# A change to a kernel

A Trainium2 kernel in Tile for eight cores. Each change is traced through the code before it is run; then its result is given, and at the end why.

## The inputs

From the reference program:

~~~python
D_MODEL = 1024
BATCH = 1
SEQ = 2048
DEPTH = 1
HEAD_DIM = 64
RET_WIDTH = D_MODEL // 4
RET_HEADS = RET_WIDTH // HEAD_DIM
RET_CHUNK = 128
CONV_WIDTH = D_MODEL // 4
CONV_K = 3
NSA_WIDTH = D_MODEL // 2
NSA_HEADS = NSA_WIDTH // HEAD_DIM
NSA_KV_GROUPS = 2
NSA_HPG = NSA_HEADS // NSA_KV_GROUPS
NSA_KV_WIDTH = NSA_KV_GROUPS * HEAD_DIM
CMP_LEN = 32
CMP_STRIDE = 16
SLC_LEN = 64
SLC_TOPK = 8
SLC_QBLOCK = 32
WIN_LEN = 256
WIN_QBLOCK = 128
MIX_WIDTH = RET_WIDTH + CONV_WIDTH + NSA_WIDTH
D_FF = 4 * D_MODEL
XPOS_BASE = 10000.0
EPS = 1e-6
NEG_INF = -1e30
FORCE_BONUS = 1e4
IN_WIDTHS = (RET_WIDTH,) * 4 + (CONV_WIDTH,) * 3 + (NSA_WIDTH,) + (NSA_KV_WIDTH,) * 6 + (3 * NSA_HEADS,)
IN_WIDTH = sum(IN_WIDTHS)
kernel_name = 'hybrid_retnet_shortconv_nsa_block'
_drawn_inputs = setup_float32
def setup_float32(seed: int = 0) -> dict:
    key = jax.random.key(0)
    ks = jax.random.split(key, 18)
    f32 = jnp.float32
    def nrm(k, shape, scale):
        return jax.random.normal(k, shape, f32) * scale
    return {
        'x': nrm(ks[0], (BATCH, SEQ, D_MODEL), 1.0),
        'norm_mix': 1.0 + nrm(ks[1], (DEPTH, D_MODEL), 0.05),
        'w_in': nrm(ks[2], (DEPTH, D_MODEL, IN_WIDTH), D_MODEL ** -0.5),
        'conv_w': nrm(ks[3], (DEPTH, CONV_K, CONV_WIDTH), CONV_K ** -0.5),
        'nsa_q_norm': 1.0 + nrm(ks[4], (DEPTH, HEAD_DIM), 0.05),
        'nsa_k_norm': 1.0 + nrm(ks[5], (DEPTH, HEAD_DIM), 0.05),
        'cmp_pe_k': nrm(ks[6], (DEPTH, CMP_LEN, HEAD_DIM), 0.1),
        'cmp_w1_k': nrm(ks[7], (DEPTH, CMP_LEN * HEAD_DIM, HEAD_DIM), (CMP_LEN * HEAD_DIM) ** -0.5),
        'cmp_w2_k': nrm(ks[8], (DEPTH, HEAD_DIM, HEAD_DIM), HEAD_DIM ** -0.5),
        'cmp_pe_v': nrm(ks[9], (DEPTH, CMP_LEN, HEAD_DIM), 0.1),
        'cmp_w1_v': nrm(ks[10], (DEPTH, CMP_LEN * HEAD_DIM, HEAD_DIM), (CMP_LEN * HEAD_DIM) ** -0.5),
        'cmp_w2_v': nrm(ks[11], (DEPTH, HEAD_DIM, HEAD_DIM), HEAD_DIM ** -0.5),
        'w_out': nrm(ks[12], (DEPTH, MIX_WIDTH, D_MODEL), MIX_WIDTH ** -0.5),
        'norm_mlp': 1.0 + nrm(ks[13], (DEPTH, D_MODEL), 0.05),
        'w_up': nrm(ks[14], (DEPTH, D_MODEL, D_FF), D_MODEL ** -0.5),
        'w_down': nrm(ks[15], (DEPTH, D_FF, D_MODEL), D_FF ** -0.5),
    }
def setup_float32(seed=0):
    import zlib
    import numpy as np
    out = dict(_drawn_inputs(seed))
    spreads = {}
    factors = {'nsa_q_norm': 8.0, 'nsa_k_norm': 8.0, 'cmp_pe_k': 8.0, 'cmp_pe_v': 3.375}
    for name, (base, spread) in spreads.items():
        noise = np.random.default_rng([zlib.crc32(name.encode()), seed]).standard_normal(out[name].shape)
        drawn = base * np.exp(spread * noise) if base else spread * noise
        out[name] = jnp.asarray(drawn.astype(out[name].dtype))
    for name, factor in factors.items():
        out[name] = (out[name] * factor).astype(out[name].dtype)
    return out
def setup_inputs():
    return {k: jnp.asarray(v).astype(jnp.bfloat16) for k, v in setup_float32(0).items()}
~~~

## The kernel

This version passes the check below. Parts that the changes do not touch are left out, as marked.

~~~python
import numpy as np
import ml_dtypes
import concourse.bass as bass
import concourse.tile as tile
from concourse import mybir
F32 = mybir.dt.float32
BF = mybir.dt.bfloat16
FH = mybir.dt.float16
ALU = mybir.AluOpType
AF = mybir.ActivationFunctionType
AX = mybir.AxisListType
P = 128
EPS = 1e-6
NEG = -60000.0
GROUPS = [list(range(8))]
# ... lines 16 to 88 left out
def kernel(tc, ins, outs):
    nc = tc.nc
    V, S, G, T, SY = nc.vector, nc.scalar, nc.gpsimd, nc.tensor, nc.sync
    pid = nc.partition_id()
# ... lines 93 to 97 left out
    def rs_a(pool, ss, n, shape, newton=True):
        ln = pool.tile(list(shape), F32, name="rs_ln", tag="rs_ln%d" % shape[1])
        ms = pool.tile(list(shape), F32, name="rs_ms", tag="rs_ms%d" % shape[1])
        V.tensor_scalar(out=ms[:], in0=ss, scalar1=1.0 / n, scalar2=EPS, op0=ALU.mult, op1=ALU.add)
        S.activation(out=ln[:], in_=ms[:], func=AF.Ln)
        S.activation(out=ln[:], in_=ln[:], func=AF.Exp, scale=-0.5)
# ... lines 104 to 107 left out
        V.tensor_tensor(out=y2[:], in0=y[:], in1=y[:], op=ALU.mult)
        V.tensor_tensor(out=y2[:], in0=y2[:], in1=ms[:], op=ALU.mult)
        V.tensor_scalar(out=y2[:], in0=y2[:], scalar1=-0.5, scalar2=1.5, op0=ALU.mult, op1=ALU.add)
        V.tensor_tensor(out=out, in0=y[:], in1=y2[:], op=ALU.mult)
    with tc.sbuf_pool(name="cst", bufs=1) as cst, \
# ... lines 113 to 120 left out
        attp = att.__enter__()
        win = tc.sbuf_pool(name="win", bufs=1, side="right")
# ... lines 123 to 133 left out
        S.dma_start(out=idb[:], in_=tab["idb"][:, :])
        S.dma_start(out=gT[:], in_=ins["norm_mix"][0].rearrange("(k p) -> p k", p=P))
        SY.dma_start(out=xb[:, 0, :], in_=xd[bass.ds(offs[0], 128), :])
        SY.dma_start(out=xb[:, 1, :], in_=xd[bass.ds(offs[1], 128), :])
        SY.dma_start(out=wA[:], in_=wv[:, :, 2304:2560])
        S.dma_start(out=id32[:], in_=tab["id32"][:, :])
        SY.dma_start(out=xh[0:2, :], in_=xd[bass.ds(1918 - pid * 128, 2), :])
        SY.dma_start(out=xh[2:4, :], in_=xd[bass.ds((pid * 128 + 2046) % 2048, 2), :])
        SY.dma_start(out=wQ[:], in_=wv[:, :, 1792:2304])
        w1all = winp.tile([P, 2, 32, P], BF, name="w1all", tag="w1wc")
        pe_n = winp.tile([32, 2, 128], BF, name="pe_n")
        for i, nm in enumerate(("k", "v")):
            SY.dma_start(out=w1all[0:64, i, :, 0:64], in_=ins["cmp_w1_" + nm][0].rearrange("(p d) e -> d p e", d=64))
            for c in range(2):
                SY.dma_start(out=pe_n[:, i, c * 64:c * 64 + 64], in_=ins["cmp_pe_" + nm][0])
            G.memset(w1all[0:64, i, :, 64:128], 0.0)
            G.memset(w1all[64:128, i, :, 0:64], 0.0)
        w2b = attp.tile([P, 2, P], BF, name="w2b")
        w2f = attp.tile([P, 2, P], F32, name="w2f")
        V.memset(w2b[:], 0.0)
        hmask = winp.tile([P, 1], F32, name="hmask")
        SY.dma_start(out=wB[:], in_=wv[:, :, 2560:3096])
        id16 = cst.tile([P, P], FH, name="id16")
        SY.dma_start(out=id16[:], in_=tab["id16"][:, :])
        gq = attp.tile([64, 2], BF, name="gq")
        SY.dma_start(out=gq[:, 0:1], in_=ins["nsa_q_norm"].rearrange("a d -> d a"))
        SY.dma_start(out=gq[:, 1:2], in_=ins["nsa_k_norm"].rearrange("a d -> d a"))
        SY.dma_start(out=hmask[:], in_=tab["hmask"][bass.ds(pid * 128, 128), :])
        SY.dma_start(out=wR[:, :, 0:512], in_=wv[:, :, 256:768])
        xpos = winp.tile([P, 2, 2, 8, 32], F32, name="xpos")
        selt = attp.tile([P, 2, 64], F32, name="selt")
        cmpm = attp.tile([P, 2, 128], FH, name="cmpm")
        for s in range(2):
            SY.dma_start(out=xpos[:, s].rearrange("p a h d -> p (a h d)"), in_=tab["xpos"][bass.ds(offs[s], 128), :])
        SY.dma_start(out=wR[:, :, 512:768], in_=wv[:, :, 0:256])
        SY.dma_start(out=wR[:, :, 768:1024], in_=wv[:, :, 768:1024])
        for i, nm in enumerate(("k", "v")):
            for c in range(2):
                SY.dma_start(out=w2b[c * 64:c * 64 + 64, i, c * 64:c * 64 + 64], in_=ins["cmp_w2_" + nm][0])
        for s in range(2):
            SY.dma_start(out=cmpm[:, s, :], in_=tab["cmpm"][bass.ds(offs[s], 128), :])
        KSR = attp.tile([97, 16, 2, 128], FH, name="KSR")
        KSO = attp.tile([97, 2, 2, 128], FH, name="KSO")
        KWR = attp.tile([64, 12, 512], FH, name="KWR", tag="kwr")
        KWO = attp.tile([97, 2, 2, 128], FH, name="KWO")
        KWG = attp.tile([97, 2, 2, 2, 128], FH, name="KWG")
        VSO = attp.tile([P, 2, 2, 65], BF, name="VSO")
        VWO = attp.tile([P, 2, 2, 65], BF, name="VWO")
        VSR = attp.tile([P, 16, 2, 65], BF, name="VSR")
        VWR = attp.tile([P, 12, 260], BF, name="VWR", tag="vwr")
        VWG = attp.tile([P, 2, 2, 130], BF, name="VWG")
        STO = attp.tile([P, 256], BF, name="STO")
        STR = attp.tile([P, 8, 256], BF, name="STR")
        ABO = attp.tile([P, 64], F32, name="ABO")
# ... lines 188 to 194 stand in the diff
        SY.dma_start(out=KWGf[64:97, :], in_=tab["pen"][bass.ds(pid * 33, 33), :])
        SY.dma_start(out=QWf[64:96], in_=tab["qaug"][:, :])
        wmask = cst.tile([P, 384], FH, name="wmask")
        SY.dma_start(out=wmask[:], in_=tab["wmask"][:, :])
        m01 = cst.tile([P, P], F32, name="m01")
        SY.dma_start(out=m01[:], in_=tab["m01"][:, :])
        gdec = attp.tile([P, 2], F32, name="gdec")
        SY.dma_start(out=gdec[:], in_=tab["gdec"][:, :])
        cw = attp.tile([P, 2, 3], F32, name="cw")
        cwb = attp.tile([P, 2, 3], BF, name="cwb")
        for i in range(2):
            SY.dma_start(out=cwb[:, i, :], in_=ins["conv_w"][0][:, i * 128:(i + 1) * 128].rearrange("k c -> c k"))
        SY.dma_start(out=KSO[64:97].rearrange("p a b c -> p (a b c)"), in_=tab["kaug"][:, :])
        SY.dma_start(out=KSR[64:97].rearrange("p r g c -> p (r g c)"), in_=tab["eind"][:, :])
        for s in range(2):
            SY.dma_start(out=selt[:, s, :], in_=tab["sel"][bass.ds(offs[s], 128), :])
        mxb = attp.tile([P, 2, 11], F32, name="mxb")
        SY.dma_start(out=mxb[:].rearrange("p a b -> p (a b)"), in_=tab["mxb"][bass.ds(pid * 128, 128), :])
        vmask = attp.tile([P, 7, 2], F32, name="vmask")
        SY.dma_start(out=vmask[:].rearrange("p a b -> p (a b)"), in_=tab["vmask"][bass.ds(pid * 128, 128), :])
        gmT = cst.tile([P, 8], BF, name="gmT")
        SY.dma_start(out=gmT[:], in_=ins["norm_mlp"][0].rearrange("(k p) -> p k", p=P))
        mixT = cst.tile([P, 8, 256], BF, name="mixT")
        G.memset(KWR[:, 0:2, :], 0.0)
        G.memset(VWR[:, 0:2, :], 0.0)
        G.memset(VSO[:, :, :, 64:65], 1.0)
        G.memset(VWO[:, :, :, 64:65], 1.0)
        cctx = tc.collective(replica_groups=GROUPS, sems=6,
                             shared_outs=[ABR[:], KSR[0:64], VSR[:], KWR[:, 2:10, :], VWR[:, 2:10, :], STR[:]])
        cc = cctx.__enter__()
        sAB, sKS, sVS, sKW, sVW, sST = cc.sems
        def send(out, in_, sem, pat="R p f -> S p R f"):
            return cc.remote_dma_broadcast_einops(out, in_, remote_sem=sem, repeat=pat)
        def recv(sem, inc, out):
            cc.wait_inc(sem, inc, acquire=[out])
        ET = mybir.EngineType
        man = tc.manual_schedule(engines={ET.PE, ET.Pool, ET.DVE, ET.Activation})
        man.__enter__()
        ones = winp.tile([P, P], F32, name="ones")
        hTh = winp.tile([P, 8, 260], FH, name="hTh")
        hTl = winp.tile([P, 8, 256], FH, name="hTl")
# ... lines 236 to 243 left out
        for s in range(2):
            for hf in range(2):
                pt = PM(BF)
# ... lines 247 to 257 left out
        S.activation(out=sqj[0:4], in_=xh[:], func=AF.Square, accum_out=ss3[0:4, 2:3])
# ... lines 259 to 265 left out
        V.tensor_scalar(out=dg[0:4, 256:260], in0=id32[0:4, 0:4], scalar1=rs3[0:4, 2:3], scalar2=None, op0=ALU.mult)
# ... lines 267 to 273 left out
        prs = PM()
# ... lines 275 to 277 left out
        S.copy(out=rsb[:], in_=prs[:, 0:260])
        def proj(pp, w, c0, n, s, part=0, of=1):
# ... lines 280 to 285 left out
        V.tensor_tensor(out=kc32[:], in0=pk[:, 0:256], in1=rsb[:, 0:256], op=ALU.mult)
        S.copy(out=kcE[:, 0, 0:256], in_=kc32[:])
        V.tensor_tensor(out=vcE[:, 0:256], in0=pk[:, 512:768], in1=rsb[:, 0:256], op=ALU.mult)
        V.tensor_tensor(out=kcE[:, 1, 0:256], in0=kc32[:], in1=kcE[:, 0, 0:256], op=ALU.subtract)
# ... lines 290 to 295 left out
        S.copy(out=kcE[:, 0, 256:288], in_=ppe[:, 0:32])
        S.copy(out=vcE[:, 256:288], in_=ppe[:, 32:64])
# ... lines 298 to 314 left out
        V.tensor_copy(out=abl[:], in_=pv4[:, :, 1, :])
        V.tensor_tensor(out=abs_[:, 0:2, :], in0=pv4[:, :, 0, :], in1=abl[:], op=ALU.add)
        V.tensor_copy(out=abs_[:, 2:4, :], in_=pab[:, 72:108].rearrange("c (b h) -> c b h", b=2))
        V.tensor_copy(out=ABO[:].rearrange("p (a h) -> p a h", a=4), in_=abs_[:, :, 0:16])
        incAB = send(ABR[:], ABO[:], sAB)
        recv(sAB, incAB, ABR[:])
        wk = tc.sbuf_pool(name="wk", bufs=1)
# ... lines 322 to 331 left out
        V.tensor_tensor(out=hTh[:, :, 256:260], in0=pth[:, 0:32].rearrange("p (k t) -> p k t", k=8),
                        in1=gT[:].unsqueeze(2).broadcast_to([P, 8, 4]), op=ALU.mult)
# ... lines 334 to 344 left out
        gcol = attp.tile([64, 1], F32, name="gcol")
        V.tensor_scalar(out=gcol[:], in0=gq[:, 0:1], scalar1=0.125, scalar2=None, op0=ALU.mult)
        V.tensor_tensor(out=gcol[:], in0=gcol[:], in1=gq[:, 1:2], op=ALU.mult)
        rs2b = winp.tile([P, 260], F32, name="rs2b", tag="dg")
        V.tensor_tensor(out=rs2b[:], in0=rsb[:], in1=rsb[:], op=ALU.mult)
        V.tensor_scalar(out=rs2b[:, 258:260], in0=rs2b[:, 258:260], scalar1=hmask[:], scalar2=None, op0=ALU.mult)
# ... lines 351 to 358 left out
        V.tensor_scalar(out=ce[:], in0=cT[:], scalar1=-80.0, scalar2=None, op0=ALU.max)
        def sigm(t):
            S.activation(out=t, in_=t, func=AF.Exp, scale=-1.0)
            S.activation(out=t, in_=t, func=AF.Ln, bias=ones[:, 0:1])
            S.activation(out=t, in_=t, func=AF.Exp, scale=-1.0)
        sigm(ce[:])
        V.tensor_copy(out=w2f[:], in_=w2b[:])
        rq = winp.tile([P, 16], F32, name="rq")
        rs_b(winp, rq[:], stq)
        V.tensor_tensor(out=cT[:], in0=cT[:], in1=ce[:], op=ALU.mult)
        V.tensor_tensor(out=zq[:].rearrange("p s h d -> p (s h) d"), in0=zq[:].rearrange("p s h d -> p (s h) d"),
                        in1=rq[:].unsqueeze(2).broadcast_to([P, 16, 64]), op=ALU.mult)
        kn = winp.tile([P, 2, 4, 64], FH, name="kn", tag="kn")
# ... lines 372 to 374 left out
        def b_ev(s, pp):
            pv = pp.rearrange("p (a b c) -> p a b c", a=2, b=2)
            rs = rs3[:, s:s + 1]
            S.activation(out=sqk[:, s].rearrange("p (a g) d -> p a (g d)", a=2), in_=pv[:, :, 0, :], func=AF.Square, scale=rs)
            S.activation(out=zk[:, s].rearrange("p (a g) d -> p a (g d)", a=2), in_=pv[:, :, 0, :], func=AF.Copy, scale=rs)
            for a, vo in enumerate((VSO, VWO)):
                S.activation(out=vo[:, s, :, 0:64], in_=pv[:, a, 1, :].rearrange("p (g d) -> p g d", g=2), func=AF.Copy, scale=rs)
            V.reduce_sum(out=ssk[:, s * 4:s * 4 + 4], in_=sqk[:, s], axis=AX.X)
# ... lines 383 to 386 left out
        gts = attp.tile([P, 2, 24], F32, name="gts")
# ... lines 388 to 391 left out
        def k_out(s):
            pt = PM(FH)
            for i in range(4):
                T.transpose(pt[0:64, i * 128:(i + 1) * 128], kn[:, s, i, :], id16[:])
            S.copy(out=KWO[0:64, s].rearrange("p g k -> p (g k)"), in_=pt[0:64, 256:512])
            V.tensor_copy(out=KSO[0:64, s].rearrange("p g k -> p (g k)"), in_=pt[0:64, 0:256])
        def q_out(s):
            for g in range(2):
# ... lines 400 to 407 stand in the diff
        sg = attp.tile([P, 2, 256], F32, name="sg")
        def ret_mm(s, pr_, hf):
            proj(pr_[:, hf * 512:hf * 512 + 512], wR, hf * 512, 512, s)
        zzs, zgs = {}, {}
        def ret_e1(s, pr_):
            rs = rs3[:, s:s + 1]
            zz = winp.tile([P, 8, 64], F32, name="zz", bufs=4, tag="z2k")
            zzs[s] = zz
            S.activation(out=zz[:, 4:8, :].rearrange("p h d -> p (h d)"), in_=pr_[:, 0:256], func=AF.Copy, scale=rs)
            S.activation(out=zv[:, s, :], in_=pr_[:, 256:512], func=AF.Copy, scale=rs)
            S.activation(out=zz[:, 0:4, :].rearrange("p h d -> p (h d)"), in_=pr_[:, 512:768], func=AF.Copy, scale=rs)
            S.activation(out=sg[:, s, :], in_=pr_[:, 768:1024], func=AF.Copy, scale=rs)
        def ret_e2(s):
            zr = zzs[s][:].rearrange("p h (d two) -> p h d two", two=2)
            ko = kq[:, s].rearrange("p h (d two) -> p h d two", two=2)
            ca, sa = xpos[:, s, 0], xpos[:, s, 1]
            tt = winp.tile([P, 4, 8, 32], F32, name="tt", tag="wA")
            t1, t2, t3, t4 = (tt[:, i] for i in range(4))
            zgs[s] = winp.tile([P, 256], F32, name="zg", tag="kc32")
            G.tensor_scalar(out=zgs[s][:], in0=sg[:, s, :], scalar1=-80.0, scalar2=None, op0=ALU.max)
            G.tensor_tensor(out=t3, in0=zr[:, :, :, 1], in1=ca, op=ALU.mult)
            G.tensor_tensor(out=t4, in0=zr[:, :, :, 0], in1=sa, op=ALU.mult)
            G.tensor_tensor(out=ko[:, :, :, 1], in0=t3, in1=t4, op=ALU.add)
            V.tensor_tensor(out=t1, in0=zr[:, :, :, 0], in1=ca, op=ALU.mult)
            V.tensor_tensor(out=t2, in0=zr[:, :, :, 1], in1=sa, op=ALU.mult)
            V.tensor_tensor(out=ko[:, :, :, 0], in0=t1, in1=t2, op=ALU.subtract)
        def ret_e3(s):
            sigm(zgs[s][:])
            G.tensor_tensor(out=sg[:, s, :], in0=sg[:, s, :], in1=zgs[s][:], op=ALU.mult)
        qkT = attp.tile([P, 2, 4, 128], BF, name="qkT")
        scT = attp.tile([P, 2, 4, 128], BF, name="scT")
        def ret_state(s):
            pst = PM()
            for hp in range(2):
                T.matmul(pst[:, hp * 128:(hp + 1) * 128], lhsT=kq[:, s, 4 + hp * 2:6 + hp * 2, :].rearrange("p h d -> p (h d)"),
                         rhs=zv[:, s, hp * 128:(hp + 1) * 128], start=True, stop=True)
            for hp in range(2):
                for o in range(2):
                    ro = slice(o * 64, o * 64 + 64)
                    c0 = s * 128 + hp * 64
                    S.activation(out=STO[ro, c0:c0 + 64], in_=pst[ro, hp * 128 + o * 64:hp * 128 + o * 64 + 64],
                                 func=AF.Copy, scale=gdec[ro, hp:hp + 1])
        def ret_T(s):
            pt = PM(BF)
            for i in range(4):
                T.transpose(pt[:, i * 128:(i + 1) * 128], kq[:, s, 2 * i:2 * i + 2, :].rearrange("p h d -> p (h d)"), idb[:])
            S.copy(out=qkT[:, s].rearrange("p h q -> p (h q)"), in_=pt[:])
        def ret_scores(s):
            psc = PB()
            for h in range(4):
                ro = slice((h % 2) * 64, (h % 2) * 64 + 64)
                c0 = (h % 2) * 512 + (h // 2) * 128
                T.matmul(psc[:, c0:c0 + 128], lhsT=qkT[ro, s, 2 + h // 2, :], rhs=qkT[ro, s, h // 2, :],
                         start=True, stop=True)
            for o in range(2):
                V.tensor_tensor(out=scT[:, s].rearrange("p (a o) q -> p o a q", o=2)[:, o],
                                in0=psc[:, o * 512:o * 512 + 256].rearrange("p (h q) -> p h q", h=2),
                                in1=m01[:].unsqueeze(1).broadcast_to([P, 2, 128]), op=ALU.mult)
# ... lines 466 to 476 left out
        S.activation(out=sqc[:].rearrange("p g d -> p (g d)"), in_=pkc[:, 0:128], func=AF.Square)
        S.copy(out=kc[:].rearrange("p g d -> p (g d)"), in_=pkc[:, 0:128])
        V.reduce_sum(out=ssc[:], in_=sqc[:], axis=AX.X)
# ... lines 480 to 484 left out
        V.tensor_tensor(out=kc[:], in0=kc[:], in1=rcc[:].unsqueeze(2).broadcast_to([P, 2, 64]), op=ALU.mult)
        S.copy(out=vc[:].rearrange("p g d -> p (g d)"), in_=pkc[:, 128:256])
# ... lines 487 to 490 left out
        kcT = wkp.tile([64, 2, 128], F32, name="kcT")
        S.copy(out=kcT[:].rearrange("p g n -> p (g n)"), in_=ptc[0:64, 0:256])
        q_out(0)
        stk = rs_a(winp, ssk[:], 64.0, (P, 8))
        V.tensor_tensor(out=kn[:].rearrange("p s k d -> p (s k) d"), in0=zk[:].rearrange("p s k d -> p (s k) d"),
                        in1=stk[0][:].unsqueeze(2).broadcast_to([P, 8, 64]), op=ALU.mult)
# ... lines 497 to 503 left out
        cst_ = {}
        def cmp_a(c):
            s, g = units[c]
            pt = PM()
# ... lines 508 to 514 stand in the diff
            V.tensor_scalar(out=mx[:], in0=mx[:], scalar1=-0.5 * NEG, scalar2=None, op0=ALU.min)
            cst_[c] = (pt, mx)
        def cmp_b(c):
            s, g = units[c]
            pt, mx = cst_[c]
            sm = wkp.tile([P, 4], F32, name="smc", bufs=2)
            sc = wkp.tile([P, 4, 128], F32, name="sc", bufs=2)
            for h in range(4):
                S.activation(out=sc[:, h, :], in_=pt[:, h * 128:(h + 1) * 128], func=AF.Exp, bias=mx[:, h:h + 1],
                             accum_out=sm[:, h:h + 1])
# ... lines 525 to 532 left out
        def cmp_b2(c):
            pcb = wkp.tile([P, 4, 128], BF, name="pcb", bufs=2)
            S.copy(out=pcb[:], in_=cst_[c][:])
            cst_[c] = pcb
        def cmp_c(c):
# ... lines 538 to 540 left out
            pcT = wkp.tile([P, 4, 128], BF, name="pcT", tag="prw", bufs=6)
            S.copy(out=pcT[:].rearrange("p h q -> p (h q)"), in_=ptp[:])
            cst_[c] = pcT
        def cmp_d(c0):
            acc = PM()
            for c in (c0, c0 + 1):
                for h in range(4):
                    o = (c - c0) * 256 + h * 64
                    T.matmul(acc[:, o:o + 64], lhsT=cst_[c][:, h, :], rhs=vc[:, units[c][1], :], start=True, stop=True)
            s = units[c0][0]
            gv = gts[:, s, :].rearrange("p (h b) -> p h b", b=3)[:, :, 0]
            V.tensor_tensor(out=onsa[:, s], in0=acc[:].rearrange("p (h d) -> p h d", h=8),
                            in1=gv.unsqueeze(2).broadcast_to([P, 8, 64]), op=ALU.mult)
# ... lines 554 to 570 left out
        def conv_u(i):
# ... lines 572 to 591 left out
        def win_s(u):
            s, g = units[u]
            mx = wkp.tile([P, 4], FH, name="mxw", bufs=2)
            for hp in range(2):
# ... lines 596 to 606 left out
                V.tensor_reduce(out=mx[:, hp * 2:hp * 2 + 2],
                                in_=pb[:].rearrange("p (h c) -> p h c", h=2)[:, :, 0:384],
                                axis=AX.X, op=ALU.max, negate=True)
            wst[u] = mx
        def win_row(u):
            s, g = units[u]
            pr = PM()
            for h in range(4):
                T.matmul(pr[96:97, h * 128:(h + 1) * 128], lhsT=wst[u][:, h:h + 1], rhs=id16[:], start=True, stop=True,
                         tile_position=(0, 96))
            S.copy(out=QW[96:97, s, g].rearrange("p h q -> p (h q)"), in_=pr[96:97, :])
        def win_t(u):
            s, g = units[u]
            out = []
            qr = QW[0:97, s, g].rearrange("p h q -> p (h q)")
            for kt in range(3):
                lh = KWG[0:97, s, kt, g, :] if kt < 2 else KWO[0:97, s, g, :]
                pt = PM()
                if kt != 1:
                    T.matmul(pt[:].rearrange("p (h q) -> p h q", h=4), lhsT=wmask[:, kt * 128:(kt + 1) * 128],
                             rhs=id16[:].unsqueeze(1).broadcast_to([P, 4, 128]), start=True, stop=False)
                T.matmul(pt[:], lhsT=lh, rhs=qr, start=(kt == 1), stop=True)
                pr = wkp.tile([P, 4, 128], FH, name="prw", tag="prw", bufs=6)
                S.activation(out=pr[:].rearrange("p h q -> p (h q)"), in_=pt[:], func=AF.Exp)
                out.append(pr)
            wst[u] = out
# ... lines 633 to 640 left out
        def win_v(u):
            s, g = units[u]
            acc = PM()
            av = acc[:, 0:260].rearrange("p (h c) -> p h c", h=4)
            for kt in range(3):
                vv = VWG[:, s, kt, g * 65:(g + 1) * 65] if kt < 2 else VWO[:, s, g, :]
                for h in range(4):
                    T.matmul(av[:, h, :], lhsT=wst[u][kt][:, h, :], rhs=vv, start=(kt == 0 and h == 0),
                             stop=(kt == 2), skip_group_check=True)
            gv = gts[:, s, :].rearrange("p (h b) -> p h b", b=3)[:, g * 4:g * 4 + 4, 2]
            finish(av, gv, onsa[:, s, g * 4:g * 4 + 4, :], [P, 4], "fw")
        def choose():
# ... lines 653 to 659 left out
            msk = wkp.tile([P, 4, 32], FH, name="msk")
# ... lines 661 to 664 left out
            for c in range(4):
                m8 = wkp.tile([P, 8], F32, name="m8", bufs=4)
# ... lines 667 to 673 left out
                                in1=selt[:, s, 32:64].unsqueeze(1).broadcast_to([P, 2, 32]), op=ALU.mult)
            V.tensor_scalar(out=msk[:], in0=im2[:], scalar1=1.0, scalar2=-NEG, op0=ALU.subtract, op1=ALU.mult)
            return msk
        def mask_T(msk):
            pm = PM(FH)
# ... lines 679 to 685 stand in the diff
                S.copy(out=KWG[0:64, 0, o].rearrange("p g k -> p (g k)"),
                              in_=KWR[:, bass.ds(pid + 4 - o, 1), 0:256].rearrange("p o c -> p (o c)"))
            S.copy(out=KWG[0:64, 1].rearrange("p o g k -> p o (g k)"), in_=KWR[:, bass.ds(pid, 2), 256:512])
            for o in range(2):
                S.copy(out=VWG[:, 0, o], in_=VWR[:, bass.ds(pid + 4 - o, 1), 0:130].rearrange("p o c -> p (o c)"))
# ... lines 691 to 697 stand in the diff
                G.tensor_tensor(out=TS[:, c + 1], in0=TS[:, c], in1=gdec[:].unsqueeze(2).broadcast_to([P, 2, 64]), op=ALU.mult)
                G.tensor_tensor(out=TS[:, c + 1], in0=TS[:, c + 1],
                                in1=STR[:, rk_, sl * 128:(sl + 1) * 128].rearrange("p (a e) -> p a e", a=2), op=ALU.add)
            return TS
        def ret_pick(TS):
            V.tensor_copy(out=SBo[:, 0], in_=TS[:, bass.ds(15 - pid, 1)].rearrange("p o a e -> p (o a) e"))
            V.tensor_copy(out=SBo[:, 1], in_=TS[:, bass.ds(pid, 1)].rearrange("p o a e -> p (o a) e"))
        def ret_out(s):
            zo = wkp.tile([P, 4, 64], F32, name="zo", bufs=1, tag="z1a")
            sq = wkp.tile([P, 4, 64], F32, name="sqo", bufs=1, tag="z1b")
            for o in range(2):
                po = PM()
                ro = slice(o * 64, o * 64 + 64)
                for a in range(2):
                    h = 2 * a + o
                    T.matmul(po[:, a * 64:a * 64 + 64], lhsT=scT[:, s, h, :], rhs=zv[:, s, h * 64:(h + 1) * 64], start=True, stop=False)
                    T.matmul(po[:, a * 64:a * 64 + 64], lhsT=qkT[ro, s, a, :], rhs=SBo[ro, s, a, :], start=False, stop=True)
                pov = po[:, 0:128].rearrange("p (a d) -> p a d", d=64)
                V.tensor_copy(out=zo[:].rearrange("p (a o) d -> p o a d", o=2)[:, o], in_=pov)
            V.tensor_tensor(out=sq[:], in0=zo[:], in1=zo[:], op=ALU.mult)
            sso = wkp.tile([P, 4], F32, name="sso", bufs=2)
            V.reduce_sum(out=sso[:], in_=sq[:], axis=AX.X)
            return zo, sq, sso
        def ret_fin(s, st):
            zo, sq, sso = st
            ro = rs_a(wkp, sso[:], 64.0, (P, 4))[0]
            G.tensor_tensor(out=sq[:], in0=zo[:], in1=ro[:].unsqueeze(2).broadcast_to([P, 4, 64]), op=ALU.mult)
            G.tensor_tensor(out=ynat[:, s, 0:256], in0=sq[:].rearrange("p h d -> p (h d)"), in1=sg[:, s, :], op=ALU.mult)
        sst_ = {}
        sunits = [(0, 0), (0, 1), (1, 0), (1, 1)]
        dsl = [bass.ds(((pid + (j + 1)) >> 3).with_bounds(min_val=0, max_val=1), 1) for j in range(7)]
        def gather_q(p0, p1):
            for j in range(7):
                SY.dma_start(out=QD[p0:p1, j].rearrange("p g h q -> p (g h q)"),
                             in_=QS[p0:p1, dsl[j]].rearrange("p o g h q -> p (o g h q)"))
        def gather_k():
            V.tensor_copy(out=KSD.rearrange("p j g k -> p j (g k)"),
                          in_=KSR[:, bass.ds(pid + 1, 7)].rearrange("p j g k -> p j (g k)"))
        def gather_v():
            for g in range(2):
                G.tensor_tensor(out=V01[:, :, g], in0=VSR[:, bass.ds(pid + 1, 7), g, :].unsqueeze(2).broadcast_to([P, 7, 2, 65]),
                                in1=vmask[:].unsqueeze(3).broadcast_to([P, 7, 2, 65]), op=ALU.mult)
        def sel_s(u):
# ... lines 741 to 755 left out
            for hh in range(2):
                h = hp * 2 + hh
                for i in range(2):
# ... lines 759 to 765 left out
                    V.tensor_reduce(out=mxp[:, hh, 2 + 4 * i:6 + 4 * i], in_=pb[:].rearrange("p (j k) -> p j k", j=4),
                                    axis=AX.X, op=ALU.max, negate=True)
# ... lines 768 to 776 left out
        def sel_row(u):
            g, hp = sunits[u]
            hs = slice(hp * 2, hp * 2 + 2)
            pr = PM()
            for s in range(2):
                for hh in range(2):
                    c0 = (s * 2 + hh) * 128
                    T.matmul(pr[96:97, c0:c0 + 128], lhsT=sst_[u][:, s, hh:hh + 1], rhs=id16[:], start=True, stop=True,
                             tile_position=(0, 96))
            rowv = pr[96:97, :].rearrange("p (s h q) -> p s h q", s=2, h=2)
            if u < 2:
                S.copy(out=QS[96:97, :, g, hs, :], in_=rowv)
            else:
                V.tensor_copy(out=QS[96:97, :, g, hs, :], in_=rowv)
            for j in range(7):
                SY.dma_start(out=QD[96:97, j, g, hs, :].rearrange("p h q -> p (h q)"),
                             in_=QS[96:97, dsl[j], g, hs, :].rearrange("p o h q -> p (o h q)"))
        SIZES = (4, 4, 3, 3, 3)
        def sel_fin(u, av):
# ... lines 796 to 798 left out
            rc = wkp.tile([P, 2, 2], F32, name="rc", tag="fsr", bufs=2)
# ... lines 800 to 802 left out
            tmp = wkp.tile([P, 2, 2, 64], F32, name="ftmp", tag="fwt", bufs=2)
            V.tensor_tensor(out=tmp[:], in0=av[..., 0:64], in1=rc[:].unsqueeze(3).broadcast_to([P, 2, 2, 64]), op=ALU.mult)
            (V if u == 3 else G).tensor_tensor(
                out=ynat[:, :, 256 + h0 * 64:384 + h0 * 64].rearrange("p s (h d) -> p s h d", h=2),
                in0=onsa[:, :, h0:h0 + 2, :], in1=tmp[:], op=ALU.add)
        def sel_t(u, gi):
            g, hp = sunits[u]
            hs = slice(hp * 2, hp * 2 + 2)
            n, i0 = SIZES[gi], sum(SIZES[:gi])
            pb = PB()
            for i in range(n):
                t_ = i0 + i
                o = pb[:, i * 256:(i + 1) * 256]
                if t_ < 2:
                    T.matmul(o.rearrange("p (h q) -> p h q", h=2), lhsT=wmask[:, 256:384],
                             rhs=id16[:].unsqueeze(1).broadcast_to([P, 2, 128]), start=True, stop=False)
                    kk, qq = KSO[0:97, t_, g, :], QS[0:97, t_, g, hs, :]
                elif t_ < 10:
                    kk, qq = KSR[0:97, 6 + t_, g, :], QS[0:97, 0, g, hs, :]
# ... lines 822 to 828 stand in the diff
                    sst_["acc"] = ACC()
                acc = sst_["acc"][:, 0:260].rearrange("p (h c) -> p h c", h=2)
                for i in range(n):
                    t_ = i0 + i
                    for hh in range(2):
                        if t_ < 10:
                            sl = t_ if t_ < 2 else 0
                            vv = VSO[:, t_, g, :] if t_ < 2 else VSR[:, 6 + t_, g, :]
                            o = acc[:, hh, sl * 65:(sl + 1) * 65]
                        else:
                            vv, o = V01[:, t_ - 10, g].rearrange("p s d -> p (s d)"), acc[:, hh, :]
                        T.matmul(o, lhsT=pr[:, i, hh, :], rhs=vv, start=(t_ == 0 and hh == 0), stop=True, skip_group_check=True)
                if gi == len(SIZES) - 1:
                    sel_fin(u, sst_["acc"][:, 0:260].rearrange("p (h s c) -> p s h c", h=2, s=2))
            return pv
        ss = [sel_s(u) for u in range(4)]
        def steps(u, n):
            for _ in range(n):
                next(ss[u], None)
# ... lines 848 to 855 left out
        incKW = send(KWR[:, 2:10, :], KWO[0:64].rearrange("p s g k -> p (s g k)"), sKW)
        incVW = send(VWR[:, 2:10, :], VWO[:].rearrange("p s g d -> p (s g d)"), sVW)
        incKS = incVS = 0
        for s in range(2):
            incKS += send(KSR[0:64, s * 8:(s + 1) * 8].rearrange("p r g k -> p r (g k)"),
                          KSO[0:64, s].rearrange("p g k -> p (g k)"), sKS)
            incVS += send(VSR[:, s * 8:(s + 1) * 8].rearrange("p r g d -> p r (g d)"),
# ... lines 863 to 869 left out
        V.tensor_copy(out=cw[:], in_=cwb[:])
# ... lines 871 to 888 left out
        recv(sKW, incKW, KWR[:, 2:10, :])
        recv(sVW, incVW, VWR[:, 2:10, :])
        for i in range(2):
            G.tensor_copy(out=KWR[:, 10 + i, 0:256], in_=KWR[:, 9 - i, 256:512])
            G.tensor_copy(out=VWR[:, 10 + i, 0:130], in_=VWR[:, 9 - i, 130:260])
        win_slices()
        conv_e(1, pcB, None)
        mask_T(msk)
        QD = attp.tile([97, 7, 2, 4, 128], FH, name="QD", tag="kwr")
        DYN = attp.tile([P, 7, 516], FH, name="DYN", tag="vwr")
        KSD = DYN[0:97, :, 0:256].rearrange("p j (g k) -> p j g k", g=2)
        V01 = DYN[:, :, 256:516].rearrange("p j (g s d) -> p j g s d", g=2, s=2)
        gather_q(0, 96)
        win_s(0)
        pbB = ACC()
# ... lines 904 to 958 stand in the diff
                T.transpose(pt[:, i * 128:(i + 1) * 128], ynat[:, s, t_ * 128:(t_ + 1) * 128], idb[:])
            m = tl[0] if tl[0] < 2 else tl[0] + 2
# ... lines 961 to 967 stand in the diff
                T.matmul(pso[s][c], lhsT=mixT[:, kt, s * 128:(s + 1) * 128], rhs=wo[:, kt, c * 512:(c + 1) * 512],
                         start=False, stop=(last and i == len(kts) - 1))
        def out_0(s, c, kts):
            if pso[s][c] is None:
                pso[s][c] = (PM if s == 0 else PB)()[:, 0:512]
                T.matmul(pso[s][c], lhsT=idb[:], rhs=xb[:, s, c * 512:(c + 1) * 512], start=True, stop=False)
            out_mm(s, c, kts, False)
        def out_1(s, c):
            cs = slice(c * 512, (c + 1) * 512)
# ... lines 977 to 993 stand in the diff
                for _ in range(2):
                    if queue:
                        steps(queue.pop(0), 1)
# ... lines 997 to 1018 stand in the diff
        out_0(1, 0, (0, 1, 2, 3, 4, 5, 6))
        mix_T(0, (5,))
        mix_T(1, (5,))
        out_1(0, 0)
        out_1(0, 1)
        out_0(1, 1, (0, 1, 2, 3, 4, 5, 6))
        wm2p.__exit__(None, None, None)
        wk.__exit__(None, None, None)
        att.__exit__(None, None, None)
        with tc.sbuf_pool(name="mlp", bufs=1) as mp:
            wdn = mp.tile([P, 32, 1024], BF, name="wdn")
            wdv = ins["w_down"][0].rearrange("(f p) c -> p f c", p=P)
            for i in range(8):
                SY.dma_start(out=wdn[:, i * 4:i * 4 + 4, :], in_=wdv[:, i * 4:i * 4 + 4, :])
            h2T = mp.tile([P, 8, 256], FH, name="h2T")
            def h2_T(s):
                for hf in range(2):
                    pt = PM(FH)
                    for k in range(4):
                        kt = hf * 4 + k
                        T.transpose(pt[:, k * 128:(k + 1) * 128], x1h[:, s, kt * 128:(kt + 1) * 128], id16[:])
                    V.tensor_tensor(out=h2T[:, hf * 4:hf * 4 + 4, s * 128:(s + 1) * 128],
                                    in0=pt[:].rearrange("p (k t) -> p k t", k=4),
                                    in1=gmT[:, hf * 4:hf * 4 + 4].unsqueeze(2).broadcast_to([P, 4, 128]), op=ALU.mult)
            uT = mp.tile([P, 32, 256], BF, name="uT")
            def up(pu, f, s0, n):
                for kt in range(8):
                    T.matmul(pu, lhsT=wu[:, kt, f * 128:(f + 1) * 128], rhs=h2T[:, kt, s0:s0 + n], start=(kt == 0), stop=(kt == 7))
            def up_out(pu, dst, k):
                ur = mp.tile([P, 512], BF, name="ur", bufs=3)
                urv = ur[:].rearrange("p (f t) -> p f t", f=k)
                S.activation(out=ur[:], in_=pu, func=AF.Relu)
                V.tensor_tensor(out=dst, in0=urv, in1=urv, op=ALU.mult)
# ... lines 1052 to 1060 stand in the diff
                    up(pu[:, i * 128:(i + 1) * 128], f4 * 4 + i, 0, 128)
                if f4 == 0:
                    h2_T(1)
                up_out(pu[:], uT[:, f4 * 4:f4 * 4 + 4, 0:128], 4)
            for f4 in range(2):
# ... lines 1066 to 1071 left out
                for i in range(2):
                    up(pu[:, i * 256:(i + 1) * 256], f2 * 2 + i, 0, 256)
                up_out(pu[:], uT[:, f2 * 2:f2 * 2 + 2, :], 2)
            ev = [wm.tile([P, 8, 1024], BF, name="ev0", tag="wo"), wm.tile([P, 8, 1024], BF, name="ev1", tag="wu")]
            pieces = ((0, 0, 512), (0, 512, 512), (1, 0, 256), (1, 256, 256), (1, 512, 256), (1, 768, 128), (1, 896, 128))
# ... lines 1077 to 1086 stand in the diff
            def arrive(k):
                s, c0, n = pieces[k]
                every = ev[s][:, :, c0:c0 + n]
                oc.wait_inc(oc.sems[k], incs[k], acquire=[every])
                if s == 1:
                    SY.dma_start(out=od[0:1024, c0:c0 + n].rearrange("(r p) c -> p r c", p=P), in_=every)
                else:
                    for r in range(8):
                        blk = 15 - r
                        SY.dma_start(out=od[blk * 128:(blk + 1) * 128, c0:c0 + n], in_=every[:, r, :])
            incs = []
            for k, (s, c0, n) in enumerate(pieces):
                po = PM()
                for f in range(32):
# ... lines 1101 to 1107 stand in the diff
                if k < 5:
                    arrive(k)
                elif k == 6:
                    arrive(5)
                    arrive(6)
            octx.__exit__(None, None, None)
        wmp.__exit__(None, None, None)
        man.__exit__(None, None, None)
~~~

## The check

Each version is built for the chip and then run in the instruction-level simulator with its race detector on. The run must end, and the outputs must be finite and agree with the reference within bounds. A version can fail by a data race, a semaphore race, a deadlock, NaN or inf, wrong values, a read of memory that it has not written, or a refusal by the build. The simulator fills memory that was never written with NaN and refuses most reads of bytes that still belong to an earlier tile. Tile gives a tile its slot at its first write; tiles of one tag take their slots in the order in which the code first writes them, while other ready work may be reordered; a deadlock over slots is found when the kernel is built.

## Change 1, to the kernel above

~~~diff
--- before.py
+++ after.py
@@ -188,7 +188,7 @@
         ABR = attp.tile([P, 8, 64], F32, name="ABR")
         QS = attp.tile([97, 2, 2, 4, 128], FH, name="QS")
         QW = attp.tile([97, 2, 2, 4, 128], FH, name="QW")
-        Q32 = cst.tile([64, 2, 2, 4, 128], F32, name="Q32", tag="x1q")
+        Q32 = [[cst.tile([64, 4, 128], F32, name="Q32", tag="x1q", bufs=4) for _ in range(2)] for _ in range(2)]
         KWGf = KWG[:].rearrange("p a b c d -> p (a b c d)")
         QWf = QW[:].rearrange("p a b c d -> p (a b c d)")
         SY.dma_start(out=KWO[64:97].rearrange("p a b c -> p (a b c)"), in_=tab["kaug"][:, :])
@@ -400,8 +400,8 @@
                 pt = PM()
                 for h in range(4):
                     T.transpose(pt[0:64, h * 128:(h + 1) * 128], zq[:, s, g * 4 + h, :], id32[:])
-                S.activation(out=Q32[:, s, g].rearrange("p h q -> p (h q)"), in_=pt[0:64, :], func=AF.Copy, scale=gcol[:])
-                V.tensor_copy(out=QS[0:64, s, g], in_=Q32[:, s, g])
+                S.activation(out=Q32[s][g][:].rearrange("p h q -> p (h q)"), in_=pt[0:64, :], func=AF.Copy, scale=gcol[:])
+                V.tensor_copy(out=QS[0:64, s, g], in_=Q32[s][g][:])
                 V.tensor_copy(out=QW[0:64, s, g], in_=QS[0:64, s, g])
         zv = attp.tile([P, 2, 256], BF, name="zv")
         kq = winp.tile([P, 2, 8, 64], BF, name="kq")
@@ -508,7 +508,7 @@
             T.matmul(pt[:].rearrange("p (h n) -> p h n", h=4), lhsT=id16[:],
                      rhs=cmpm[:, s, :].unsqueeze(1).broadcast_to([P, 4, 128]), start=True, stop=False, skip_group_check=True)
             for h in range(4):
-                T.matmul(pt[:, h * 128:(h + 1) * 128], lhsT=Q32[:, s, g, h, :], rhs=kcT[:, g, :], start=False, stop=True,
+                T.matmul(pt[:, h * 128:(h + 1) * 128], lhsT=Q32[s][g][:, h, :], rhs=kcT[:, g, :], start=False, stop=True,
                          skip_group_check=True)
             mx = wkp.tile([P, 4], F32, name="mxc", bufs=2)
             V.tensor_reduce(out=mx[:], in_=pt[:].rearrange("p (h n) -> p h n", h=4), axis=AX.X, op=ALU.max, negate=True)
@@ -679,7 +679,7 @@
             for c in range(4):
                 T.transpose(pm[64:96, c * 128:(c + 1) * 128], msk[:, c, :], id16[:])
             for c in range(4):
-                (V.tensor_copy if c % 2 else S.copy)(out=QS[64:96, c // 2, c % 2],
+                V.tensor_copy(out=QS[64:96, c // 2, c % 2],
                               in_=pm[64:96, c * 128:(c + 1) * 128].unsqueeze(1).broadcast_to([32, 4, 128]))
         def win_slices():
             for o in range(2):
@@ -691,7 +691,7 @@
             S.copy(out=VWG[:, 1], in_=VWR[:, bass.ds(pid, 2), 130:260])
         SBo = attp.tile([P, 2, 2, 64], BF, name="SBo")
         def ret_prefix():
-            TS = cst.tile([P, 16, 2, 64], F32, name="TS", tag="x1q")
+            TS = wm2.tile([P, 16, 2, 64], F32, name="TS")
             G.memset(TS[:, 0], 0.0)
             for c in range(15):
                 rk_, sl = (c, 1) if c < 8 else (15 - c, 0)
@@ -822,7 +822,7 @@
                 else:
                     kk, qq = KSD[0:97, t_ - 10, g, :], QD[0:97, t_ - 10, g, hs, :]
                 T.matmul(o, lhsT=kk, rhs=qq.rearrange("p h q -> p (h q)"), start=(t_ >= 2), stop=True)
-            pr = wm2.tile([P, 4, 2, 128], FH, name="prs", bufs=3)
+            pr = cst.tile([P, 4, 2, 128], FH, name="prs", tag="x1q", bufs=4)
             S.activation(out=pr[:, 0:n].rearrange("p i h q -> p (i h q)"), in_=pb[:, 0:n * 256], func=AF.Exp)
             def pv():
                 if gi == 0:
@@ -904,55 +904,25 @@
         conv_mm(pbB[:, 0:260], 1, 0)
         conv_e(1, None, pbB)
         sigm(gts[:])
-        win_s(1)
-        ret_e2(0)
+        win_s(2)
         win_row(0)
         win_t(0)
+        ret_e2(0)
         recv(sKS, incKS, KSR[0:64])
         recv(sVS, incVS, VSR[:])
-        conv_u(0)
         steps(0, 5)
-        ret_e3(0)
-        ret_e2(1)
         cmp_d(0)
         cmp_d(2)
         gather_k()
-        win_row(1)
-        win_t(1)
-        ret_e3(1)
+        win_row(2)
+        win_t(2)
+        ret_e3(0)
+        gather_v()
         steps(0, 9)
-        ret_state(0)
-        ret_state(1)
+        win_v(0)
         sel_row(0)
-        ret_T(0)
-        ret_T(1)
-        conv_u(1)
-        incST = send(STR[:], STO[:], sST)
-        gather_v()
-        win_v(0)
         steps(1, 5)
-        ret_scores(0)
-        ret_scores(1)
-        win_v(1)
-        win.__exit__(None, None, None)
-        wmp = tc.sbuf_pool(name="wm", bufs=1, side="right")
-        wm = wmp.__enter__()
-        wo = wm.tile([P, 8, 1024], BF, name="wo", tag="wo")
-        wu = wm.tile([P, 8, 4096], BF, name="wu", tag="wu")
-        wuv = ins["w_up"][0].rearrange("(k p) c -> p k c", p=P)
-        wov = ins["w_out"][0].rearrange("(k p) c -> p k c", p=P)
-        def prefetch(i):
-            if i < 2:
-                SY.dma_start(out=wo[:, :, i * 512:(i + 1) * 512], in_=wov[:, :, i * 512:(i + 1) * 512])
-            else:
-                SY.dma_start(out=wu[:, :, (i - 2) * 512:(i - 1) * 512], in_=wuv[:, :, (i - 2) * 512:(i - 1) * 512])
-        wm2p = tc.sbuf_pool(name="wm2", bufs=1, side="right")
-        wm2 = wm2p.__enter__()
-        ynat = wm2.tile([P, 2, 768], BF, name="ynat")
-        prefetch(0)
-        recv(sST, incST, STR[:])
-        cctx.__exit__(None, None, None)
-        TS = ret_prefix()
+        win_v(2)
         def mix_T(s, tl):
             pt = PM(BF)
             for i, t_ in enumerate(tl):
@@ -961,7 +931,6 @@
             V.tensor_copy(out=mixT[:, m:m + len(tl), s * 128:(s + 1) * 128],
                           in_=pt[:, 0:len(tl) * 128].rearrange("p (i t) -> p i t", t=128))
         pso = [[None, None], [None, None]]
-        x1 = cst.tile([P, 2, 1024], F32, name="x1", tag="x1q")
         x1h = cst.tile([P, 2, 1024], FH, name="x1h")
         def out_mm(s, c, kts, last):
             for i, kt in enumerate(kts):
@@ -977,17 +946,15 @@
             out_mm(s, c, (7,), True)
             S.copy(out=x1h[:, s, cs], in_=pso[s][c])
         pend = None
-        npre = 1
+        npre = 0
         queue = [1] * 4 + [2] * 9 + [3] * 9
-        fill = {(0, 0): lambda: win_s(2), (0, 1): lambda: win_row(2), (0, 2): lambda: win_t(2), (0, 3): lambda: win_v(2),
-                (0, 4): lambda: win_s(3), (1, 0): lambda: win_row(3), (1, 1): lambda: win_t(3), (1, 2): lambda: win_v(3),
-                (1, 4): lambda: ret_pick(TS)}
+        fill = {(0, 1): lambda: win_s(1), (0, 4): lambda: win_row(1), (1, 0): lambda: win_t(1), (1, 1): lambda: win_v(1),
+                (1, 2): lambda: win_s(3), (1, 3): lambda: win_row(3), (1, 4): lambda: win_t(3), (2, 0): lambda: win_v(3),
+                (2, 2): lambda: ret_pick(TS)}
         for u in range(4):
             for gi in range(5):
                 pv = sel_t(u, gi)
-                if (gi == 2 and u < 2) or (gi == 1 and u == 2):
-                    sel_row(u + 1)
-                if gi % 2 == 1 or gi == 4:
+                if npre and (gi % 2 == 1 or gi == 4):
                     if npre < 10:
                         prefetch(npre)
                         npre += 1
@@ -997,22 +964,63 @@
                 if pend:
                     pend()
                 pend = pv
+                if (u, gi) in ((0, 1), (1, 1), (2, 0)):
+                    sel_row(u + 1)
                 if (u, gi) in fill:
                     fill[(u, gi)]()
-                if u == 2 and gi in (1, 3):
-                    o_ = ret_out(gi // 2)
-                if u == 2 and gi in (2, 4):
-                    ret_fin(gi // 2 - 1, o_)
-                if u == 2 and gi in (3, 4):
-                    mix_T(gi - 3, (2, 3))
-                if u == 3 and gi < 2:
-                    mix_T(gi, (0, 1))
+                if (u, gi) == (0, 0):
+                    ret_e2(1)
+                    ret_e3(1)
+                if (u, gi) == (0, 2):
+                    ret_state(0)
+                    ret_state(1)
+                    ret_T(0)
+                    ret_T(1)
+                    incST = send(STR[:], STO[:], sST)
+                if (u, gi) == (0, 3):
+                    conv_u(1)
+                    win.__exit__(None, None, None)
+                    wmp = tc.sbuf_pool(name="wm", bufs=1, side="right")
+                    wm = wmp.__enter__()
+                    wo = wm.tile([P, 8, 1024], BF, name="wo", tag="wo")
+                    wu = wm.tile([P, 8, 4096], BF, name="wu", tag="wu")
+                    wuv = ins["w_up"][0].rearrange("(k p) c -> p k c", p=P)
+                    wov = ins["w_out"][0].rearrange("(k p) c -> p k c", p=P)
+                    def prefetch(i):
+                        if i < 2:
+                            SY.dma_start(out=wo[:, :, i * 512:(i + 1) * 512], in_=wov[:, :, i * 512:(i + 1) * 512])
+                        else:
+                            SY.dma_start(out=wu[:, :, (i - 2) * 512:(i - 1) * 512], in_=wuv[:, :, (i - 2) * 512:(i - 1) * 512])
+                    wm2p = tc.sbuf_pool(name="wm2", bufs=1, side="right")
+                    wm2 = wm2p.__enter__()
+                    ynat = wm2.tile([P, 2, 768], BF, name="ynat")
+                    prefetch(0)
+                    npre = 1
+                if (u, gi) == (1, 0):
+                    ret_scores(0)
+                    ret_scores(1)
+                    recv(sST, incST, STR[:])
+                    cctx.__exit__(None, None, None)
+                    TS = ret_prefix()
+                if (u, gi) in ((2, 3), (2, 4)):
+                    o_ = ret_out(gi - 3)
+                if (u, gi) == (2, 3):
+                    o0 = o_
+                if (u, gi) == (2, 4):
+                    o1 = o_
+                    ret_fin(0, o0)
+                if (u, gi) == (3, 0):
+                    ret_fin(1, o1)
+                if u == 2 and gi in (1, 2):
+                    mix_T(gi - 1, (2, 3))
+                if u == 3 and gi in (2, 3):
+                    mix_T(gi - 2, (0, 1))
                 if u == 3 and gi in (1, 2):
-                    out_0(0, gi - 1, (2, 3, 4, 5))
+                    mix_T(gi - 1, (4,))
+                if u == 3 and gi in (0, 1):
+                    out_0(0, gi, (2, 3, 4, 5))
                 if u == 3 and gi in (2, 3):
-                    mix_T(gi - 2, (4,))
-                if u == 3 and gi in (3, 4):
-                    out_0(0, gi - 3, (0, 1))
+                    out_0(0, gi - 2, (0, 1))
         out_0(0, 0, (6,))
         pend()
         out_0(0, 1, (6,))
@@ -1052,9 +1060,11 @@
             h2_T(0)
             out_1(1, 0)
             out_1(1, 1)
+            x1 = [[None, None], [None, None]]
             for s in range(2):
                 for c in range(2):
-                    V.tensor_copy(out=x1[:, s, c * 512:(c + 1) * 512], in_=pso[s][c])
+                    x1[s][c] = cst.tile([P, 512], F32, name="x1", tag="x1q", bufs=4)
+                    V.tensor_copy(out=x1[s][c][:], in_=pso[s][c])
             for f4 in range(2):
                 pu = PM()
                 for i in range(4):
@@ -1077,10 +1087,13 @@
             octx = tc.collective(replica_groups=GROUPS, sems=len(pieces), shared_outs=[ev[0][:], ev[1][:]])
             oc = octx.__enter__()
             r2 = mp.tile([P, 2], F32, name="r2")
+            ss2 = mp.tile([P, 2, 2], F32, name="ss2")
             ss = mp.tile([P, 2], F32, name="ss")
-            sj = mp.tile([P, 1024], BF, name="sj")
+            sj = mp.tile([P, 512], BF, name="sj")
             for s in range(2):
-                S.activation(out=sj[:], in_=x1[:, s, :], func=AF.Square, accum_out=ss[:, s:s + 1])
+                for c in range(2):
+                    S.activation(out=sj[:], in_=x1[s][c][:], func=AF.Square, accum_out=ss2[:, s, c:c + 1])
+            V.reduce_sum(out=ss[:], in_=ss2[:], axis=AX.X)
             V.tensor_scalar(out=ss[:], in0=ss[:], scalar1=1.0 / 1024.0, scalar2=EPS, op0=ALU.mult, op1=ALU.add)
             V.reciprocal(out=r2[:], in_=ss[:])
             od = outs[0][0]
@@ -1101,7 +1114,7 @@
                     T.matmul(po[:, 0:n], lhsT=uT[:, f, s * 128:(s + 1) * 128], rhs=wdn[:, f, c0:c0 + n],
                              start=(f == 0), stop=(f == 31))
                 yo = mp.tile([P, 512], BF, name="yo", bufs=2)
-                V.scalar_tensor_tensor(out=yo[:, 0:n], in0=po[:, 0:n], scalar=r2[:, s:s + 1], in1=x1[:, s, c0:c0 + n],
+                V.scalar_tensor_tensor(out=yo[:, 0:n], in0=po[:, 0:n], scalar=r2[:, s:s + 1], in1=x1[s][c0 // 512][:, c0 % 512:c0 % 512 + n],
                                        op0=ALU.mult, op1=ALU.add)
                 incs.append(oc.remote_dma_broadcast_einops(ev[s][:, :, c0:c0 + n], yo[:, 0:n], remote_sem=oc.sems[k],
                                                            repeat="R p f -> S p R f"))
~~~

### Trace

1. The diff, hunk by hunk.
 - Hunk 1: `Q32` becomes four tiles [64, 4, 128] F32 in `cst`, tag `x1q`, bufs=4.
 - Hunks 2 and 3: `q_out` and `cmp_a` index `Q32[s][g]`.
 - Hunk 4: `mask_T` evacuates PSUM partitions 64 to 95 into `QS` with DVE only.
 - Hunk 5: `TS` moves from tag `x1q` to pool `wm2`.
 - Hunk 6: `pr` of `sel_t` moves from `wm2` (bufs=3) to `cst` tag `x1q`, bufs=4.
 - Hunk 7: the block before the unit loop is reordered and shortened. The calls to `ret_state`, `ret_T`, `ret_scores`, `conv_u`, the opening of `wm`/`wm2` and the `sST` send and receive leave it.
 - Hunk 8: the single `x1` tile goes.
 - Hunks 9 and 10: `npre`, `fill`, the `sel_row` timing and the whole per-(u, gi) plan change, including `ret_out` and `ret_fin`.
 - Hunks 11 to 13: `x1` becomes four [128, 512] F32 tiles of tag `x1q`; the sum of squares is split in two per row block; the last add indexes `x1[s][c0 // 512]`.

2. Tag `x1q` sizes. `Q32[s][g]` is 4*128*4 = 2048 bytes per partition, `pr` is 4*2*128*2 = 2048, and `x1` is 512*4 = 2048. Four slots make 8192, the old size of `Q32`. `wm2` loses 3*2048 and gains 16*2*64*4 = 8192 for `TS`, so it grows by 2048. The total cannot be formed because pool contents are left out.

3. Does the `x1q` rotation block? `Q32` is first written by `q_out(0)`, with the second call in an omitted line. Its last readers are the `cmp_a` matmuls, which precede `cmp_d(0)` and `cmp_d(2)`, and these stand before the first `sel_t`. Each `pr` is read by its `pv`, run one group later, so two are live at most against four slots. The last `pend()` runs before the `x1` writes. `x1` takes four slots and nothing follows it. The rotation has room.

4. `mask_T`: DVE reading FH from PSUM and writing SBUF is permitted, and each of the four copies keeps its own destination. No wait is lost, because Tile derives the dependences.

5. Window order. `win_s(0)` and `win_s(2)` fill the two `mxw` slots; `win_row(0)` and `win_row(2)` free them. `win_t(0)` and `win_t(2)` need 3 + 3 = 6 `prw` slots, and `cmp_d(0)` and `cmp_d(2)` stand before `win_t(2)` to release the `pcT` tiles. `win_v(0)` and `win_v(2)` then free all six. Later, `win_t(1)` at (1,0) is consumed at (1,1), and `win_t(3)` at (1,4) at (2,0). The relation of unit numbers to (s, g) is in an omitted line.

6. Pool `win` closes at (0,3). `ret_state` and `ret_T`, the printed readers of `kq`, run at (0,2), and `ret_e2(1)` at (0,0). `ret_e2` allocates `zg` with tag `kc32`; `ret_e3(0)` reads `zgs[0]` before `ret_e2(1)` writes the next one, so that tag runs in order. `ynat` opens at (0,3), and the first `sel_fin` runs from `pend` at (1,0). `prefetch` is guarded by `if npre`, which stays 0 until (0,3).

7. Receive and prefix. `incST` is set at (0,2) and `recv(sST, incST, STR[:])` stands at (1,0). `TS` is made there and picked at (2,2), while `ret_out(0)` reads `SBo` at (2,3). Every name exists before its use.

8. Is `conv_u(0)` still called? Hunk 7 deletes `conv_u(0)`; the only added call is `conv_u(1)` at (0,3). `mix_T` maps t 0,1 to `mixT` blocks 0,1, t 2,3 to 4,5 and t 4,5 to 6,7, so blocks 2 and 3 have no printed writer. `out_0(0, gi, (2, 3, 4, 5))` reads both. The body of `conv_u` is left out; if it is the writer of block 2 + i, block 2 would be unwritten memory at (3,0). This is a strong suspicion, and it concerns execution rather than the build.

9. The retention output tiles: `zo = wkp.tile([P, 4, 64], F32, name="zo", bufs=1, tag="z1a")` and `sq` with `bufs=1, tag="z1b"`. Each tag has a single slot. Formerly the calls went `ret_out(0)` at (2,1), `ret_fin(0)` at (2,2), `ret_out(1)` at (2,3), `ret_fin(1)` at (2,4), with one `zo` live at a time.
 Now (2,3) runs `ret_out(0)` and stores `o0`. At (2,4) the statement `o_ = ret_out(gi - 3)` runs first, so `ret_out(1)` is traced, and only afterwards comes `ret_fin(0, o0)`.

10. Run by hand at (2,4). `ret_out(1)` issues on DVE `V.tensor_copy(out=zo[:]...)`, the first write of the second `zo` tile. The only slot belongs to the first `zo`, whose last reader is in `ret_fin(0, o0)`: `G.tensor_tensor(out=sq[:], in0=zo[:], in1=ro[:]...)`. The DVE copy must therefore wait for that Pool instruction.
 The Pool instruction needs `ro`, from `rs_a(wkp, sso[:], ...)`. The first operation of `rs_a` is `V.tensor_scalar(out=ms[:], in0=ss, ...)` on DVE, followed by two activations on ScalarE. In code order that `V.tensor_scalar` comes after the `tensor_copy` of `ret_out(1)`.

11. Can DVE run the later `tensor_scalar` first? The section is under `tc.manual_schedule(engines={ET.PE, ET.Pool, ET.DVE, ET.Activation})`, entered before all this and exited at the end, which names DVE and by its name keeps that engine's written order. The Trainium skill's PSUM page calls the VectorE queue strict FIFO, so a blocked copy also holds everything behind it. The cycle is then complete: DVE copy of `zo` for s=1, waiting on Pool `tensor_tensor` of s=0, waiting on `ro`, waiting on DVE `tensor_scalar`, standing behind that copy.

12. Does `z1b` alter this? `sq` has the same single slot: the s=1 product into `sq` waits on `ret_fin(0)`, whose second Pool operation reads the first `sq`. It adds a second cycle of the same shape. `sso` has bufs=2 and adds none.

13. The remaining places. `mix_T(0, (0, 1))` at (3,2) follows both `ret_fin` calls, at (2,4) and (3,0). `mix_T(.., (4,))` at (3,1) and (3,2) follows the `sel_fin` of u=2, run at (3,0). The pieces of the last add stay inside one 512-column `x1` half: the starts 0, 512, 0, 256, 512, 768, 896 with their widths cross no boundary. `ss2` gets all four columns before `reduce_sum` gives [P, 2].

14. Weighing. The missing `conv_u(0)` would show only in execution and its writer is unseen. The single-slot cycle on `z1a` is in printed lines, holds on every schedule that keeps DVE in written order, and is found while the kernel is built, so it should be met first. The forecast is a deadlock over the slot of `zo`, between `ret_out(1)` and `ret_fin(0)`.

Verdict before the run: it deadlocks (chance of passing: 3 in 100).

### Result

The version deadlocked.

~~~text
concourse.bass_interp.DeadlockException: Deadlock detected!
Tile zo_1823 (needed by I-1830, InstTensorCopy from kernel.py::716) is waiting for a slot of tag 'z1a' of pool 'wk' (bufs=1); all of that tag's slots are held by zo_1793.
If the tiles on a line above must be live at the same time, raise bufs= for their tag or give some of them another tag.
Core 0, ins I-1836, InstTensorCopy from kernel.py::716 deadlocked waiting for instruction I-1830, InstTensorCopy from kernel.py::716 to start in instruction I-1836
Core 0, ins I-1837, InstTensorTensor from kernel.py::717 deadlocked waiting for instruction I-1836, InstTensorCopy from kernel.py::716 to complete in instruction I-1837
Core 0, ins I-1837, InstTensorTensor from kernel.py::717 deadlocked waiting for instruction I-1830, InstTensorCopy from kernel.py::716 to complete in instruction I-1837
Core 0, ins I-1839, InstTensorReduce from kernel.py::719 deadlocked waiting for instruction I-1837, InstTensorTensor from kernel.py::717 to complete in instruction I-1839
Core 0, ins I-1842, InstTensorScalarPtr from kernel.py::101 deadlocked waiting for instruction I-1839, InstTensorReduce from kernel.py::719 to start in instruction I-1842
Core 0, ins I-1843, InstActivation from kernel.py::102 deadlocked waiting for instruction I-1842, InstTensorScalarPtr from kernel.py::101 to complete in instruction I-1843
Core 0, ins I-1844, InstActivation from kernel.py::103 deadlocked waiting for instruction I-1843, InstActivation from kernel.py::102 to complete in instruction I-1844
Core 0, ins I-1845, InstTensorTensor from kernel.py::724 deadlocked waiting for instruction I-1844, InstActivation from kernel.py::103 to complete in instruction I-1845
Core 0, ins I-1846, InstTensorTensor from kernel.py::725 deadlocked waiting for instruction I-1845, InstTensorTensor from kernel.py::724 to complete in instruction I-1846
Core 0, ins I-1855, InstActivation from kernels/ti
~~~

## Trying a fix

Steps 9 to 11 found it: zo_1823, needed by I-1830 in `ret_out(1)`, wants the z1a slot of zo_1793. Its reader I-1845 needs I-1842 of `rs_a`, behind I-1830 on DVE. `ret_fin(0, o0)` must come first. The `conv_u(0)` of step 8 returns too.

~~~diff
--- before.py
+++ after.py
@@ -911,4 +911,5 @@
         recv(sKS, incKS, KSR[0:64])
         recv(sVS, incVS, VSR[:])
+        conv_u(0)
         steps(0, 5)
         cmp_d(0)
@@ -1003,4 +1004,6 @@
                     cctx.__exit__(None, None, None)
                     TS = ret_prefix()
+                if (u, gi) == (2, 4):
+                    ret_fin(0, o0)
                 if (u, gi) in ((2, 3), (2, 4)):
                     o_ = ret_out(gi - 3)
@@ -1009,5 +1012,4 @@
                 if (u, gi) == (2, 4):
                     o1 = o_
-                    ret_fin(0, o0)
                 if (u, gi) == (3, 0):
                     ret_fin(1, o1)
~~~

`ret_fin(0, o0)` now puts its DVE, ScalarE and Pool work ahead of the second `zo` and `sq`, so both single slots free without a cycle. `conv_u(0)` returns between `recv(sVS, ...)` and `steps(0, 5)`, as in the passing kernel, and likely fills block 2 of `mixT`. No byte is added. The remaining risk is a fault after the first deadlock, in the PSUM tiles held from (3, 0), or in left-out lines; the printed counts speak for a pass. Chance of passing: 84 in 100.

The patched version passed the check.

The run confirms that the three hunks together, which move `ret_fin(0, o0)` and restore `conv_u(0)`, pass the check; the patched version was not run on a chip. The move cures the cycle on `z1a` and, with it, the like one on `z1b`. It gives up only the written order of `ret_out(1)` before `ret_fin(0, o0)`. No run tested `conv_u(0)` alone, and that it fills block 2 of `mixT` is a guess at a left-out body, which the forecast marks as likely.

## Why change 1 failed

A tag with `bufs=1` lets a second tile be written only after the last use of the first, here a read. On an engine kept in written order, neither that reader nor anything it needs may stand behind that second write, or behind work that waits for it. The rule comes from the message (slot held) and the code (`bufs=1`, `tc.manual_schedule`). The kernel before the change had the same single slots, protected by `ret_out(0)`, `ret_fin(0, ...)`, `ret_out(1)`, `ret_fin(1, ...)` in turn.

On a chip. The build stops while the instructions are being ordered, so no program exists and nothing reaches a chip.

The trace in hindsight. The forecast was right. Steps 9 to 11 decided it. Step 12's second cycle on `z1b` is sound by the code, but the printed message names only `z1a`.

Step 5 left a gap: `win_t(0)` stands before `cmp_d(0)`, and four `pcT` plus three `prw` tiles would be 7 against `bufs=6`. Whether all four were live rests on left-out `cmp_c` calls. The kernel before the change had this order too, and so has the patched version, which passed.

Step 8's doubt about the missing `conv_u(0)` rests on a left-out body. The patched version calls it again, but no run had the deadlock cured and that call still missing, so the results leave the doubt open.

To carry over. When a change moves calls that fill and drain a tag with `bufs=1` on engines kept in written order, check that on those engines neither the old tile's last reader nor anything it needs stands behind the new tile's first write, or behind work that waits for it.
